# A change to a kernel

A Trainium2 kernel in Tile for eight cores. Each change is traced through the code before it is run; then its result is given, and at the end why.

## The inputs

From the reference program:

~~~python
D_MODEL = 1024
BATCH = 1
SEQ = 512
DEPTH = 1
HEAD_DIM = 64
RMS_EPS = 1e-6
DSWA_PATTERNS = ((128, 1), (512, 4), (2048, 16))
DSWA_HEADS_PER_GROUP = 4
DSWA_HEADS = len(DSWA_PATTERNS) * DSWA_HEADS_PER_GROUP
DSWA_BLOCK = 128
A_WIDTH = DSWA_HEADS * HEAD_DIM
GLA_HEADS = 4
GLA_DK = D_MODEL // 2 // GLA_HEADS
GLA_DV = D_MODEL // GLA_HEADS
GLA_GATE_RANK = 16
GLA_TAU = 16.0
GLA_CHUNK = 64
DSA_HEADS = 12
IDX_HEADS = 8
IDX_DIM = 64
IDX_TOPK = 256
DSA_QBLOCK = 128
REL_BUCKETS = 32
REL_MAX_DIST = 2048
N_BIAS_HEADS = DSWA_HEADS + DSA_HEADS
D_FF = -(-8 * D_MODEL // (3 * 256)) * 256
PLE_DIM = 256
_IN_WIDTHS = (
    A_WIDTH, A_WIDTH, A_WIDTH,
    GLA_HEADS * GLA_DK, GLA_HEADS * GLA_DK,
    GLA_HEADS * GLA_DV, GLA_HEADS * GLA_DV, GLA_GATE_RANK,
    DSA_HEADS * HEAD_DIM, HEAD_DIM, HEAD_DIM,
    IDX_HEADS * IDX_DIM, IDX_DIM, IDX_HEADS,
)
N_IN = sum(_IN_WIDTHS)
kernel_name = "hybrid_dswa_gla_dsa_gated_block"
_drawn_inputs = setup_float32
def setup_float32(seed: int = 0) -> dict:
    key = jax.random.key(0)
    ks = iter(jax.random.split(key, 32))
    def nrm(shape, scale):
        return jax.random.normal(next(ks), shape, jnp.float32) * scale
    def gain(shape):
        return 1.0 + nrm(shape, 0.05)
    D = D_MODEL
    return {
        "x": nrm((BATCH, SEQ, D), 1.0),
        "p": nrm((DEPTH, BATCH, SEQ, PLE_DIM), 1.0),
        "rel_bias": nrm((REL_BUCKETS, N_BIAS_HEADS), 0.2),
        "norm_mix": gain((DEPTH, D)),
        "w_in": nrm((DEPTH, D, N_IN), D ** -0.5),
        "qn_a": gain((DEPTH, HEAD_DIM)),
        "kn_a": gain((DEPTH, HEAD_DIM)),
        "qn_c": gain((DEPTH, HEAD_DIM)),
        "kn_c": gain((DEPTH, HEAD_DIM)),
        "w_alpha2": nrm((DEPTH, GLA_GATE_RANK, GLA_HEADS * GLA_DK), GLA_GATE_RANK ** -0.5),
        "b_alpha": nrm((DEPTH, GLA_HEADS * GLA_DK), 0.1),
        "gla_norm": gain((DEPTH, GLA_DV)),
        "w_out_a": nrm((DEPTH, DSWA_HEADS_PER_GROUP * HEAD_DIM, D), (DSWA_HEADS_PER_GROUP * HEAD_DIM) ** -0.5),
        "w_out_b": nrm((DEPTH, GLA_HEADS * GLA_DV, D), (GLA_HEADS * GLA_DV) ** -0.5),
        "w_out_c": nrm((DEPTH, DSA_HEADS * HEAD_DIM, D), (DSA_HEADS * HEAD_DIM) ** -0.5),
        "w_gate": nrm((DEPTH, D, 3 * D), D ** -0.5),
        "b_gate": nrm((DEPTH, 3 * D), 0.1),
        "w_o": nrm((DEPTH, D, D), D ** -0.5),
        "norm_ffn": gain((DEPTH, D)),
        "w_ffn_gate": nrm((DEPTH, D, D_FF), D ** -0.5),
        "w_ffn_up": nrm((DEPTH, D, D_FF), D ** -0.5),
        "w_ffn_down": nrm((DEPTH, D_FF, D), D_FF ** -0.5),
        "norm_ple": gain((DEPTH, D)),
        "w_ple_gate": nrm((DEPTH, D, D), D ** -0.5),
        "w_ple_proj": nrm((DEPTH, PLE_DIM, D), PLE_DIM ** -0.5),
    }
def setup_float32(seed=0):
    import zlib
    import numpy as np
    out = dict(_drawn_inputs(seed))
    spreads = {}
    factors = {'qn_a': 8.0,
     'kn_a': 8.0,
     'qn_c': 8.0,
     'kn_c': 8.0,
     'b_alpha': 3.862,
     'gla_norm': 3.583,
     'b_gate': 4.271,
     'norm_ple': 22.812,
     'rel_bias': 4.822}
    for name, (base, spread) in spreads.items():
        noise = np.random.default_rng([zlib.crc32(name.encode()), seed]).standard_normal(out[name].shape)
        drawn = base * np.exp(spread * noise) if base else spread * noise
        out[name] = __import__('jax').numpy.asarray(drawn.astype(out[name].dtype))
    for name, factor in factors.items():
        out[name] = (out[name] * factor).astype(out[name].dtype)
    return out
def setup_inputs():
    return {k: jnp.asarray(v).astype(jnp.bfloat16) for k, v in setup_float32(0).items()}
~~~

## The kernel

This version passes the check below. Parts that the changes do not touch are left out, as marked.

~~~python
import math
import ml_dtypes
import numpy as np
import concourse.bass as bass
from concourse import mybir
BF = mybir.dt.bfloat16
F32 = mybir.dt.float32
AF = mybir.ActivationFunctionType
ALU = mybir.AluOpType
AX = mybir.AxisListType
NEG = -1e30
GROUPS = [list(range(8))]
EPS = 1e-6
# ... lines 14 to 41 left out
def kernel(tc, ins, outs):
    nc = tc.nc
    out = outs[0]
    V, S, P, T, Y = nc.vector, nc.scalar, nc.gpsimd, nc.tensor, nc.sync
# ... lines 46 to 63 left out
    with contextlib.ExitStack() as es:
        W = es.enter_context(tc.tile_pool(name="w", bufs=1))
        R8 = es.enter_context(tc.tile_pool(name="r8", bufs=8))
        R = es.enter_context(tc.tile_pool(name="r", bufs=2))
        PS = es.enter_context(tc.tile_pool(name="ps", bufs=6, space=bass.MemoryType.PSUM))
        PT = es.enter_context(tc.tile_pool(name="pt", bufs=2, space=bass.MemoryType.PSUM))
# ... lines 70 to 76 left out
        def wt(shape, name, dt=BF):
            return W.tile(shape, dt, name=name, tag=TAGS.get(name, name))
        def at(shape, name, dt=BF):
            if name in B1:
                return R8.tile(shape, dt, name=name, tag="b1")
            if name in B2:
                return R.tile(shape, dt, name=name, tag="rst")
            return W.tile(shape, dt, name=name, tag=TAGS.get(name, name))
        def ps(name="ps"):
            return PS.tile([128, 512], F32, name=name, tag="ps")
        def pst(name="pst"):
            return PT.tile([128, 1024], BF, name=name, tag="pt")
        def psq_(name):
            return PT.tile([128, 512], F32, name=name, tag="pt")
        dma_log = []
        hold = []
        def wdma(out, in_):
            d = Y.dma_start(out=out, in_=in_)
            for e in hold:
                tc.add_manual_dep(d.ins, e.ins.name, mybir.DependencyInfo(mybir.DependencyClass.Sync, mybir.DependencyReason.DATA), reason="behind the exchange")
# ... lines 97 to 101 left out
            for e, sz in reversed(dma_log[:-1]):
                ahead += sz
                if ahead >= 4 * 65536 * 2:
                    tc.add_manual_dep(d.ins, e.ins.name, mybir.DependencyInfo(mybir.DependencyClass.Sync, mybir.DependencyReason.DATA), reason="bounded queue")
# ... lines 106 to 109 left out
        S.dma_start(out=cst[:], in_=c_cst[:, :])
        idb, jb, gm = cst[:, 0:128], cst[:, 128:256], cst[:, 256:384]
        gcol = wt([128, 3, 8], "gcol")
        S.dma_start(out=gcol[:, 0, :], in_=bass.AP(ins["norm_mix"], 0, [[1, 128], [128, 8]]))
# ... lines 114 to 128 left out
        colb = wt([128, 16], "colb")
# ... lines 130 to 136 left out
        wb = wab[:, 0:4096].rearrange("p (j k n) -> p j k n", j=4, k=8)
        wa = wab[:, 4096:8704].rearrange("p (k t s) -> p k t s", k=8, t=9)
        def wload(tile_, src, kk_, step):
            v = src.rearrange("(k p) n -> p k n", p=128)
            for k in range(0, kk_, step):
                wdma(tile_[:, k:k + step], v[:, k:k + step])
        ones = wt([128, 128], "ones")
        P.memset(ones[:], 1.0)
        onesf = wt([64, 128], "onesf", F32)
        P.memset(onesf[:], 1.0)
        mhalf = wt([128, 1], "mhalf", F32)
# ... lines 148 to 157 left out
        P.tensor_scalar(out=id2[:], in0=idb[:], scalar1=2.0, scalar2=None, op0=ALU.mult)
        iib = wt([128, 2, 128], "iib")
        P.memset(iib[:], 0.0)
        jj = wt([64, 128], "jj", F32)
        def rsqrt(out_ap, in_ap, n, scale, parts, eng=None):
            tmp = R.tile([128, 16], F32, name="rsm", tag="rsm")
            if eng is None:
                S.activation(tmp[0:parts, 0:n], in_ap, AF.Copy, scale=scale)
                P.tensor_scalar(out=tmp[0:parts, 0:n], in0=tmp[0:parts, 0:n], scalar1=EPS, scalar2=None, op0=ALU.add)
                P.tensor_tensor(out=out_ap, in0=tmp[0:parts, 0:n], in1=mhalf[0:parts, :].to_broadcast([parts, n]), op=ALU.pow)
            else:
                eng.tensor_scalar(out=tmp[0:parts, 0:n], in0=in_ap, scalar1=scale, scalar2=EPS, op0=ALU.mult, op1=ALU.add)
                P.tensor_tensor(out=out_ap, in0=tmp[0:parts, 0:n], in1=mhalf[0:parts, :].to_broadcast([parts, n]), op=ALU.pow)
        def row_bcast(rs, n, name, eng=None):
            dg = R.tile([64, 4, 64], F32, name="dg_" + name, tag="dg")
            (eng or P).tensor_tensor(out=dg[:, 0:n, :], in0=iif[0:64, :].unsqueeze(1).to_broadcast([64, n, 64]), in1=rs.unsqueeze(2).to_broadcast([64, n, 64]), op=ALU.mult)
            pb = ps("pbc_" + name)
            T.matmul(pb[:, 0:64 * n], onesf[:], dg[:, 0:n, :], start=True, stop=True)
            return pb
        man = tc.manual_schedule(engines={mybir.EngineType.PE, mybir.EngineType.DVE, mybir.EngineType.Activation, mybir.EngineType.Pool, mybir.EngineType.SP})
        es.enter_context(man)
        ptx = pst("pt_xo")
# ... lines 180 to 183 left out
        S.activation(junk[:], xo[:], AF.Square, accum_out=sso[:])
# ... lines 185 to 187 left out
        for h in range(2):
            sl = slice(4 * h, 4 * h + 4)
            V.tensor_tensor(out=xgf[:, sl], in0=ptxv[:, sl], in1=gcol[:, 0, sl].unsqueeze(2).to_broadcast([128, 4, 64]), op=ALU.mult)
            S.copy(uo[:, sl, 0, :], xgf[:, sl])
# ... lines 192 to 200 left out
        def col(src, off, dst_p, c, dims, n):
            P.dma_start(out=colb[dst_p:dst_p + n, c:c + 1], in_=bass.AP(src, off, dims + [[1, 1]]))
        two = [[0, 2], [1, 64]]
        col(ins["b_alpha"], ghh * 128, 0, 6, [[1, 128]], 128)
        col(ins["kn_c"], 0, 0, 1, [[1, 64]], 64)
        def proj_own(dst, col0, m, rev=True):
            for k in range(8):
                for s in range(2):
                    T.matmul(dst, wc[:, k, col0:col0 + m], uo[:, k, s, :] if rev else uo[:, k, s, ::-1], start=(k == 0 and s == 0), stop=(k == 7 and s == 1))
# ... lines 210 to 214 left out
        S.copy(rsbI[:], pbi[:, 0:64])
        xoT = at([128, 8, 64], "xoT")
        S.copy(xoT[:], ptxv)
        ikf = at([128, 64], "ikf", F32)
        V.tensor_tensor(out=ikf[:], in0=pki[:, 0:64], in1=rsbI[:], op=ALU.mult)
        mI = at([128, 2, 64], "mI")
        V.tensor_copy(mI[:, 0, :], ikf[:])
        V.tensor_tensor(out=mI[:, 1, :], in0=ikf[:], in1=mI[:, 0, :], op=ALU.subtract)
        xgn = xgf[:, :, ::-1]
        uo1 = at([128, 8, 64], "uo1")
        V.tensor_tensor(out=uo1[:], in0=xgn, in1=rsbI[:].unsqueeze(1).to_broadcast([128, 8, 64]), op=ALU.mult)
        rs2 = at([64, 1], "rs2", F32)
        V.scalar_tensor_tensor(out=rs2[:], in0=rso[:], scalar=1.0 / 64, in1=rso[:], op0=ALU.mult, op1=ALU.mult)
# ... lines 228 to 242 left out
        uG = at([128, 8, 8, 64], "uG")
        alT = at([16, 8, 64], "alT")
        iqn = at([128, 2, 256], "iqn")
        S.copy(iqn[:, 0, :], pq[:, 0:256])
        alo = at([16, 64], "alo")
        alod = S.copy(alo[:], pal[0:16, 0:64])
        V.tensor_tensor(out=iqn[:, 1, :], in0=pq[:, 0:256], in1=iqn[:, 0, :], op=ALU.subtract)
        for j, off in enumerate([hh * 128 + 2304, hh * 128 + 2816, hh * 256 + pp * 128 + 3328, hh * 256 + pp * 128 + 4352]):
            if j == 1:
                hold.append(alod)
            wdma(wb[:, j], w_in[:, bass.ds(off, 128)].rearrange("(k p) n -> p k n", p=128))
# ... lines 254 to 261 left out
        rsr = at([128, 2], "rsr", F32)
        V.tensor_copy(rsr[:, 0:1], prr[:, 0:1])
        V.scalar_tensor_tensor(out=rsr[:, 1:2], in0=rsr[:, 0:1], scalar=1.0 / 64, in1=rsr[:, 0:1], op0=ALU.mult, op1=ALU.mult)
        uTR = at([128, 8, 768], "uTR")
        uT = uTR[:, :, 0:512]
        uR = uTR[:, :, 512:768].rearrange("p k (f t) -> p k f t", f=2)
        colf = wt([128, 16], "colf", F32)
        nba = at([128, 1], "nba", F32)
        with tc.collective(replica_groups=GROUPS, shared_outs=[ika[:], uG[:], alT[:]], sems=3) as cc:
            sems = cc.sems
            incs = [cc.remote_dma_broadcast_einops(ika[:].rearrange("p r s c -> p r (s c)"), mI[:].rearrange("p s c -> p (s c)"), remote_sem=sems[0], repeat="R p f -> S p R f"),
                    cc.remote_dma_broadcast_einops(uG[:].rearrange("p r k c -> p r (k c)"), uo1[:].rearrange("p k c -> p (k c)"), remote_sem=sems[1], repeat="R p f -> S p R f")]
            incs.append(cc.remote_dma_broadcast_einops(alT[:], alo[:], remote_sem=sems[2], repeat="R p f -> S p R f"))
            col(ins["qn_c"], 0, 0, 0, two, 128)
            for i, t_ in enumerate([ika, uG, alT]):
                cc.wait_inc(sems[i], incs[i], acquire=[t_[:]])
# ... lines 278 to 286 left out
        V.tensor_scalar(out=acc[:, 0, :], in0=rls[0], scalar1=iws[:, 0:1], scalar2=None, op0=ALU.mult)
        V.scalar_tensor_tensor(out=acc[:, 1, :], in0=rls[1], scalar=iws[:, 1:2], in1=acc[:, 0, :], op0=ALU.mult, op1=ALU.add)
        V.scalar_tensor_tensor(out=acc[:, 0, :], in0=rls[2], scalar=iws[:, 2:3], in1=acc[:, 1, :], op0=ALU.mult, op1=ALU.add)
        V.scalar_tensor_tensor(out=acc[:, 1, :], in0=rls[3], scalar=iws[:, 3:4], in1=acc[:, 0, :], op0=ALU.mult, op1=ALU.add)
        def proj_hi(dst, col0, m, rev=True):
            for k in range(8):
                T.matmul(dst, wc[:, k, col0:col0 + m], uo[:, k, 0, :] if rev else uo[:, k, 0, ::-1], start=(k == 0), stop=(k == 7))
        pk = ps("pk")
        proj_hi(pk[0:64, 0:64], 768, 64, rev=False)
        proj_hi(pk[0:64, 64:128], 832, 64, rev=False)
        tabs = at([16, TW], "tabs")
        def table(j, pb):
            n = min(512, TW - 512 * j)
            T.matmul(pb[0:16, 0:n], rb[:], oh[:, 512 * j:512 * j + n], start=True, stop=True)
            S.copy(tabs[:, 512 * j:512 * j + n], pb[0:16, 0:n])
# ... lines 302 to 304 left out
        def proj_q(k0, k1):
            for k in range(k0, k1):
                T.matmul(pbq[:], wb[:, 0, k, :], uG[:, :, k, :], start=(k == 0), stop=(k == 7))
# ... lines 308 to 312 left out
        V.tensor_tensor(out=score[:], in0=pss_[:, 0:256], in1=cm[:], op=ALU.add)
# ... lines 314 to 316 left out
        P.tensor_copy(colf[:, 6:7], colb[:, 6:7])
        P.tensor_scalar(out=nba[:], in0=colb[:, 6:7], scalar1=-1.0, scalar2=None, op0=ALU.mult)
        P.tensor_copy(colf[:, 1:2], colb[:, 1:2])
        kg = at([64, 64], "kg", F32)
        S.activation(kg[:], pk[0:64, 0:64], AF.Copy, scale=colf[0:64, 1:2])
        pssk = psq_("pssk")
# ... lines 323 to 326 left out
        S.activation(zab, pz[:], AF.Abs, bias=colf[:, 6:7])
        S.activation(zab, zab, AF.Exp, scale=-1.0)
        S.activation(zmn, pz[:], AF.Relu, bias=nba[:, 0:1], scale=-1.0)
        def copy_uT(k):
            P.tensor_copy(uT[:, k:k + 2, :].rearrange("p k (r c) -> p k r c", r=8), uG[:, :, k:k + 2, :].rearrange("p r k c -> p k r c"))
# ... lines 332 to 334 left out
        S.activation(zab, zab, AF.Ln, bias=1.0)
        P.tensor_tensor(out=rsk[:], in0=rsk[:], in1=rso[:], op=ALU.mult)
        dgk = R.tile([64, 4, 64], F32, name="dg_k", tag="dg")
        P.tensor_tensor(out=dgk[:, 0:1, :], in0=iif[0:64, :].unsqueeze(1).to_broadcast([64, 1, 64]), in1=rsk[:].unsqueeze(2).to_broadcast([64, 1, 64]), op=ALU.mult)
        P.tensor_scalar(out=colf[:, 0:1], in0=colb[:, 0:1], scalar1=0.125, scalar2=None, op0=ALU.mult)
        P.tensor_tensor(out=zmn, in0=zmn, in1=zab, op=ALU.add)
# ... lines 341 to 345 left out
        def top(r0, r1, *between):
            between = list(between)
            for r in range(r0, r1):
# ... lines 349 to 351 left out
                if r < 15:
                    nxt = work[:, r % 2, :]
                    V.match_replace(out=nxt, in_to_replace=vals[:, 8 * r + 1:8 * r + 9], in_values=cur[0], imm_value=-3e38)
                    cur[0] = nxt
                if between:
# ... lines 357 to 372 stand in the diff
        def ycol(src, off, dst_p, c, dims, n):
            Y.dma_start(out=colb[dst_p:dst_p + n, c:c + 1], in_=bass.AP(src, off, dims + [[1, 1]]))
        wa_order = list(enumerate([0, 1, 2, 5, 4, 7, 8, 3, 6]))
        for d, t in wa_order[:7]:
            load_wa(d, t)
        for k in range(0, 8, 4):
            wdma(wc[:, k:k + 4, 0:768], wc_src[:, k:k + 4, 0:768])
            if k == 0:
                Y.dma_start(out=tabd[:], in_=tabs[:])
        for d, t in wa_order[7:]:
            load_wa(d, t)
# ... lines 384 to 396 stand in the diff
        biasA = at([128, 2, 768], "biasA")
        for r in range(2):
            Y.dma_start(out=biasA[:, r, 0:512], in_=tab_ap(TC0 + 1 - r, [[4, 128], [1, 512]]))
            for g in range(2):
                Y.dma_start(out=biasA[:, r, 512 + 128 * g:640 + 128 * g], in_=tab_ap((1 + g) * TW + TC1 + 256 * g, [[1, 128], [1, 128]]))
        wg = wt([128, 8, 384], "wg")
        wg_src = ins["w_gate"][0][:, bass.ds(pid * 384, 384)].rearrange("(k p) n -> p k n", p=128)
        for k in range(0, 8, 2):
            wdma(wg[:, k:k + 2], wg_src[:, k:k + 2])
        Y.dma_start(out=colb[:, 7:10], in_=bass.AP(ins["b_gate"], pid * 384, [[1, 128], [128, 3]]))
        Y.dma_start(out=gcol[:, 1, :], in_=bass.AP(ins["norm_ffn"], 0, [[1, 128], [128, 8]]))
        Y.dma_start(out=gcol[:, 2, :], in_=bass.AP(ins["norm_ple"], 0, [[1, 128], [128, 8]]))
        top(1, 5)
        V.tensor_tensor(out=mk[:, 0:64], in0=pbk_[0:64, 0:64], in1=kg[:], op=ALU.mult)
        kva = at([64, 8, 128], "kva")
        cmk = tc.collective(replica_groups=GROUPS, shared_outs=[kva[:]], sems=1)
        cck = cmk.__enter__()
        (semk,) = cck.sems
        inck = cck.remote_dma_broadcast_einops(kva[:], mk[:], remote_sem=semk, repeat="R p f -> S p R f")
        copy_uT(6)
        P.tensor_copy(uR, uT.rearrange("p k (t f) -> p k f t", f=4)[:, :, bass.ds(gpp * 2, 2), :])
        bcum = bpack[:, 2, :]
        V.tensor_tensor_scan(out=bcum, data0=scm[:], data1=zmn, initial=0.0, op0=ALU.mult, op1=ALU.add)
        ep = bpack[:, 3, :]
        en = bpack[:, 4, :]
        S.activation(en, bcum, AF.Exp, scale=1.0 / 16)
        S.activation(ep, bcum, AF.Exp, scale=-1.0 / 16)
# ... lines 424 to 426 left out
        V.tensor_tensor(out=kin[:], in0=pbk[:], in1=en, op=ALU.mult)
        V.scalar_tensor_tensor(out=qin[:], in0=pbq[:], scalar=128 ** -0.5, in1=ep, op0=ALU.mult, op1=ALU.mult)
        top(7, 11)
        vB = at([128, 4, 128], "vB")
        pv = ps("pbv")
        for a in range(4):
            for k in range(8):
                T.matmul(pv[:, a * 128:(a + 1) * 128], uT[:, k, a * 128:(a + 1) * 128], wb[:, 2, k, :], start=(k == 0), stop=(k == 7))
        th = bpack[:, 2, :]
        S.activation(th, pr[:], AF.Tanh, scale=0.5)
        S.copy(vB[:], pv[:].rearrange("p (a d) -> p a d", a=4))
        prb = at([128, 512], "prb")
        S.copy(prb[:], pr[:])
        kend = at([128, 8, 64], "kend")
        P.tensor_tensor(out=kend[:], in0=kin[:].rearrange("p (n c) -> p n c", n=8), in1=ep[:, 63::64].unsqueeze(2).to_broadcast([128, 8, 64]), op=ALU.mult)
        P.tensor_scalar(out=colf[:, 2:3], in0=colb[:, 2:3], scalar1=0.125, scalar2=None, op0=ALU.mult)
        P.tensor_copy(colf[:, 3:4], colb[:, 3:4])
        P.tensor_scalar(out=colf[:, 5:6], in0=colb[:, 5:6], scalar1=0.5, scalar2=None, op0=ALU.mult)
        pA = [ps("pA0"), None]
        sqA = at([128, 14, 64], "sqA")
        vA = at([128, 8, 64], "vA")
        ssA = at([128, 14], "ssA", F32)
# ... lines 449 to 457 stand in the diff
        def norm_A(t0, t1, tmp):
            n = t1 - t0
            P.tensor_tensor(out=rA[:, t0:t1], in0=tmp[:, 0:n], in1=mhalf[:].to_broadcast([128, n]), op=ALU.pow)
        def ssum_A(t0, t1):
            n = t1 - t0
            V.tensor_reduce(out=ssA[:, t0:t1], in_=sqA[:, t0:t1], axis=AX.X, op=ALU.add)
            tmp = tmA[:, t0:t1]
            V.tensor_scalar(out=tmp[:, 0:n], in0=ssA[:, t0:t1], scalar1=1.0 / 64, scalar2=EPS, op0=ALU.mult, op1=ALU.add)
# ... lines 466 to 472 stand in the diff
        pA[1] = ps("pA1")
        kendT = at([128, 4, 128], "kendT")
# ... lines 475 to 507 stand in the diff
                sl = slice(64 * e, 64 * e + 64)
                T.matmul(psq[sl, t:t + 1], sqq[sl, t * 64:(t + 1) * 64], ones[sl, 0:1], start=True, stop=True)
# ... lines 510 to 529 stand in the diff
            a, b = n // 2, n % 2
            if n == 0:
                V.tensor_copy(stf[:, 0, :], pkv[0][:, 0:128])
            else:
                V.scalar_tensor_tensor(out=stf[:, n, :], in0=stf[:, n - 1, :], scalar=ep[:, 64 * n + 63:64 * n + 64], in1=pkv[b][:, a * 128:(a + 1) * 128], op0=ALU.mult, op1=ALU.add)
        top(15, 16)
        mB = at([128, 8, 66], "mB")
        sqo = at([128, 512], "sqo")
        rB = at([128, 8, 66], "rB")
        rG = at([128, 8, 3, 64], "rG")
# ... lines 540 to 558 stand in the diff
        mn = at([128, 129], "mn", F32)
        V.tensor_tensor(out=mn[:], in0=vals[:], in1=oth[:, 128::-1], op=ALU.min)
        thr = at([128, 1], "thr", F32)
# ... lines 562 to 588 stand in the diff
        nmC = at([128, 6], "nmC", F32)
# ... lines 590 to 596 stand in the diff
            if t % 3 == 0:
                poCs[t // 3] = ps("poC")
            poC = poCs[t // 3]
            pt = pst("pt_pC")
            for j in range(4):
                T.transpose(pt[:, j * 128:(j + 1) * 128], pCs[t][:, j * 128:(j + 1) * 128], idb[:])
            pTC = R.tile([128, 512], BF, name="pTC", tag="pTC")
            cp(pTC[:], pt[:, 0:512])
            return lambda: [T.matmul(poC[:, (t % 3) * 64:(t % 3) * 64 + 64], pTC[:, j * 128:(j + 1) * 128], vC[:, j, :], start=(j == 0), stop=(j == 3)) for j in range(4)]
        oCrs = {}
        def c_fin(g):
# ... lines 608 to 611 left out
            V.tensor_tensor(out=oCrs[g][:], in0=poCs[g][:, 0:192].rearrange("p (t d) -> p t d", t=3), in1=lr[:].unsqueeze(2).to_broadcast([128, 3, 64]), op=ALU.mult)
        def c_tr(g):
            gs = slice(3 * g, 3 * g + 3)
            pt = pst("pt_oC")
            for t in range(3):
                T.transpose(pt[0:64, t * 128:(t + 1) * 128], oCrs[g][:, t, :], idb[:])
            ptv = pt[0:64, 0:384].rearrange("p (t e q) -> p t e q", t=3, e=2)
            V.tensor_copy(oC[0:64, gs, :], ptv[:, :, 0, ::-1])
            S.copy(oC[64:128, gs, :], ptv[:, :, 1, ::-1])
        mG = at([128, 8, 3, 64], "mG")
        pgts = {}
        def gate_mm(j, k0, k1):
            if j not in pgts:
                pgts[j] = ps("pgate")
            for k in range(k0, k1):
                T.matmul(pgts[j][:], wg[:, k, 128 * j:128 * j + 128], uG[:, :, k, :], start=(k == 0), stop=(k == 7))
        def gate_fin(j):
            S.activation(mG[:, :, j, :], pgts[j][:].rearrange("p (s c) -> p s c", s=8), AF.Tanh, bias=colf[:, 7 + j:8 + j], scale=0.5)
# ... lines 630 to 633 left out
        def a_soft(r):
            pg0 = pg0s[r]
            L = R.tile([128, 768], F32, name="LA", tag="LA")
            nm = R.tile([128, 2], F32, name="nmA", tag="nmA")
            V.tensor_tensor_reduce(out=L[:, 0:512], in0=pg0[:], in1=biasA[:, r, 0:512], scale=-1.0, scalar=3e38, op0=ALU.add, op1=ALU.min, accum_out=nm[:, 0:1])
            V.tensor_tensor_reduce(out=L[:, 512:768], in0=pg12[:, r * 256:(r + 1) * 256], in1=biasA[:, r, 512:768], scale=-1.0, scalar=nm[:, 0:1], op0=ALU.add, op1=ALU.min, accum_out=nm[:, 1:2])
            pAx = at([128, 768], "pAx%d" % r)
            S.activation(pAx[:], L[:], AF.Exp, bias=nm[:, 1:2], scale=-1.0, accum_out=lA[:, r:r + 1])
            pAs.append(pAx)
        def a_out(r, cp):
            pt = pst("pt_pA")
            for j in range(6):
                T.transpose(pt[:, j * 128:(j + 1) * 128], pAs[r][:, j * 128:(j + 1) * 128], idb[:])
            pTA = R.tile([128, 768], BF, name="pTA", tag="pTA")
            cp(pTA[:], pt[:, 0:768])
            vi = [0, 1, 2, 3, 4 + 2 * r, 5 + 2 * r]
            return lambda: [T.matmul(poA[:, r * 64:r * 64 + 64], pTA[:, j * 128:(j + 1) * 128], vA[:, vi[j], :], start=(j == 0), stop=(j == 5)) for j in range(6)]
# ... lines 651 to 654 left out
            for f in range(f0, f1):
                for k in range(kn):
                    T.matmul(pys[j][:, f * 64:(f + 1) * 64], w_[:, k, f * 128:(f + 1) * 128], o_[:, k, :], start=(k == 0), stop=(k == kn - 1))
        def y_gate(j):
            g = at([128, 8, 64], "yg%d" % j)
# ... lines 660 to 665 stand in the diff
            T.transpose(ptq[:, r * 128:(r + 1) * 128], nA[:, 5 * r:5 * r + 2, :], jb[:])
# ... lines 667 to 686 stand in the diff
            T.matmul(pg0s[r][:], qkA[0:64, r * 128:(r + 1) * 128], qkB[:], start=True, stop=True)
        a_log(0)
        pg12 = ps("pg12")
        for r in range(2):
            rs_ = slice(r * 128, r * 128 + 128)
# ... lines 692 to 699 stand in the diff
            for b in range(2):
# ... lines 701 to 766 stand in the diff
        V.tensor_reduce(out=ssB[:], in_=rBv[0:64, :, :, 64:66], axis=AX.XY, op=ALU.add)
        rsB = at([64, 4], "rsB", F32)
        rsqrt(rsB[:], ssB[:], 4, 1.0 / 256, 64, V)
        c_fin(1)
        dgB = R.tile([64, 4, 64], F32, name="dg_B", tag="dg")
        V.tensor_tensor(out=dgB[:], in0=iif[0:64, :].unsqueeze(1).to_broadcast([64, 4, 64]), in1=rsB[:].unsqueeze(2).to_broadcast([64, 4, 64]), op=ALU.mult)
        c_tr(1)
        pbB = ps("pbc_B")
        T.matmul(pbB[:, 0:256], onesf[:], dgB[:], start=True, stop=True)
# ... lines 776 to 779 left out
        cc.wait_inc(semA, incA, acquire=[rcA[:]])
        cc.wait_inc(semG, incG, acquire=[rG[:]])
        cm_.__exit__(None, None, None)
        wo = wt([128, 8, 1024], "wo")
        wload(wo, ins["w_o"][0], 8, 2)
        wf = wt([128, 2, 8, 352], "wf")
        for j, nm_ in enumerate(["w_ffn_gate", "w_ffn_up"]):
            wload(wf[:, j], ins[nm_][0][:, bass.ds(pid * 352, 352)], 8, 4)
        wfd = wt([128, 3, 1024], "wfd")
        wload(wfd, ins["w_ffn_down"][0][bass.ds(pid * 352, 256), :], 2, 2)
        wdma(wfd[0:96, 2, :], ins["w_ffn_down"][0][bass.ds(pid * 352 + 256, 96), :])
# ... lines 791 to 793 left out
        for h in range(4):
            S.copy(oA[64 * (h % 2):64 * (h % 2) + 64, h // 2, :].rearrange("p (t e r) -> p t e r", e=2, r=2), rAv[:, h])
        ygb = y_gate(1)
        y_mm(0, woa, oA, 2, 0, 8)
        yga = y_gate(0)
        GAB = at([128, 8, 64], "GAB")
        V.tensor_tensor(out=GAB[:], in0=yga[:], in1=ygb[:], op=ALU.add)
        GT = at([128, 8, 64], "GT")
        ygc = at([128, 8, 64], "yg2")
        for h in range(2):
# ... lines 804 to 808 left out
            V.scalar_tensor_tensor(out=ygc[:, sl], in0=rGv[:, 16 + 4 * h:20 + 4 * h, :], scalar=1.0, in1=pyc[:, 0:256].rearrange("p (s c) -> p s c", s=4), op0=ALU.add, op1=ALU.mult)
            V.tensor_tensor(out=GT[:, sl], in0=GAB[:, sl], in1=ygc[:, sl], op=ALU.add)
# ... lines 811 to 813 left out
        for k0 in (0, 4):
            for f in range(8):
                for k in range(k0, k0 + 4):
                    T.matmul(phs[f // 4][:, (f % 4) * 64:(f % 4) * 64 + 64], wo[:, k, f * 128:(f + 1) * 128], GT[:, k, :], start=False, stop=(k == 7 and f % 4 == 3))
        hT = at([128, 8, 64], "hT", F32)
        def row_stats(sq, nm_, scale, fill=None):
# ... lines 820 to 825 left out
            V.scalar_tensor_tensor(out=dg[:, 0, :], in0=iif[0:64, :], scalar=scale, in1=rs[:].to_broadcast([64, 64]), op0=ALU.mult, op1=ALU.mult)
            if fill is not None:
                fill()
            pb = ps("pbc_" + nm_)
            T.matmul(pb[:, 0:64], onesf[:], dg[:, 0, :], start=True, stop=True)
            return pb
        def warm(n):
            pw_ = ps("pwarm")
            for i in range(n):
                T.matmul(pw_[:], idb[:], scm[:], start=True, stop=True)
# ... lines 836 to 840 left out
        with tc.collective(replica_groups=GROUPS, shared_outs=[fT[0], fT[1], rsbA[:]], sems=3) as cc:
            sems = cc.sems
            incs = []
            for h in range(2):
                sl = slice(4 * h, 4 * h + 4)
                phv = phs[h][:, 0:256].rearrange("p (k c) -> p k c", k=4)
                V.scalar_tensor_tensor(out=fo[:, sl], in0=phv, scalar=0.5, in1=gcol[:, 1, sl].unsqueeze(2).to_broadcast([128, 4, 64]), op0=ALU.mult, op1=ALU.mult)
                S.activation(sqf[:, sl], phv, AF.Square, scale=0.5)
# ... lines 849 to 852 left out
            pb = row_stats(sqf, "f", 0.5, lambda: warm(5))
            rsm = at([128, 64], "rsmf", F32)
            V.tensor_copy(rsm[:], pb[:, 0:64])
            incs.append(cc.remote_dma_broadcast_einops(rsbA[:], rsm[:], remote_sem=sems[2], repeat="R p f -> S p R f"))
            cc.wait_inc(sems[0], incs[0], acquire=[fT[0]])
            cc.wait_inc(sems[1], incs[1], acquire=[fT[1]])
            cc.wait_inc(sems[2], incs[2], acquire=[rsbA[:]])
# ... lines 860 to 864 left out
        for m in range(3):
# ... lines 866 to 870 left out
            if m == 0:
                wple = wt([128, 10, 1024], "wple")
                hold.append(zi)
                wload(wple, ins["w_ple_proj"][0], 2, 2)
                wload(wple[:, 2:10], ins["w_ple_gate"][0], 8, 2)
# ... lines 876 to 879 left out
            V.scalar_tensor_tensor(out=z[0:mw, :], in0=tf[0:mw, :], scalar=1.0, in1=z[0:mw, :], op0=ALU.add, op1=ALU.mult)
# ... lines 881 to 898 left out
        with tc.collective(replica_groups=GROUPS, shared_outs=[mrD[:, 1, 512 * a:512 * b] for a, b in pieces], sems=3) as cc:
            sems = cc.sems
            incs = []
            for i, (a, b) in enumerate(pieces):
# ... lines 903 to 908 left out
                for f in range(a, b):
                    src = pds[f][:].rearrange("p (s c) -> p s c", s=8)
                    V.tensor_copy(mDs[i][:, 0:4, f - a, :], src[:, 0:4])
                    S.copy(mDs[i][:, 4:8, f - a, :], src[:, 4:8])
                incs.append(cc.remote_dma_broadcast_einops(rDs[i].rearrange(flat), mDs[i].rearrange(flat), remote_sem=sems[i], rearrange="R p S f -> S p R f"))
            pt = pst("pt_p")
            for k in range(2):
                T.transpose(pt[:, k * 64:(k + 1) * 64], po[:, k * 128:(k + 1) * 128], idb[0:64, 0:64])
            S.copy(pT[:], pt[:, 0:128].rearrange("p (k c) -> p k c", k=2))
            for i in range(3):
                cc.wait_inc(sems[i], incs[i], acquire=[mrD[:, 1, 512 * pieces[i][0]:512 * pieces[i][1]]])
        def sum_piece(i):
# ... lines 921 to 923 left out
            for s in range(8):
                T.matmul(pr2[:, 0:64 * n], idb[:], rDs[i][:, s, :, :], start=(s == 0), stop=(s == 7))
            V.tensor_tensor(out=h2[:, a:b], in0=pr2[:, 0:64 * n].rearrange("p (k c) -> p k c", k=n), in1=hT[:, a:b], op=ALU.add)
            V.tensor_tensor(out=eo[:, a:b], in0=h2[:, a:b], in1=gcol[:, 2, a:b].unsqueeze(2).to_broadcast([128, n, 64]), op=ALU.mult)
# ... lines 928 to 939 left out
        S.activation(prs[:], ppr[:].rearrange("p (k c) -> p k c", k=8), AF.Copy, scale=0.5)
        for h in range(2):
            pzs.append(ps("pz2"))
            T.matmul(pzs[h][:, 0:256], zer[:], eo[:, 0:3, :].rearrange("p k c -> p (k c)")[:, 0:64].unsqueeze(1).to_broadcast([128, 4, 64]), start=True, stop=False)
# ... lines 944 to 954 left out
        for i, (a, b) in enumerate(outs_):
# ... lines 956 to 962 left out
            V.tensor_tensor(out=t2, in0=pzs[a // 4][:, c0:c0 + 64 * n].rearrange("p (k c) -> p k c", k=n), in1=rse[:].unsqueeze(1).to_broadcast([128, n, 64]), op=ALU.mult)
            S.activation(t2, t2, AF.Tanh)
        with tc.collective(replica_groups=GROUPS, shared_outs=[oAll[:, 1024 * a:1024 * b] for a, b in outs_], sems=3) as cc:
            sems = cc.sems
            incs = []
            for i, (a, b) in enumerate(outs_):
# ... lines 969 to 973 left out
                pt = pst("pt_o")
# ... lines 975 to 978 left out
            for i, (a, b) in enumerate(outs_):
                cc.wait_inc(sems[i], incs[i], acquire=[oAll[:, 1024 * a:1024 * b]])
        for i, (a, b) in enumerate(outs_):
            Y.dma_start(out=out[0][:, 128 * a:128 * b].rearrange("(s p) d -> p s d", p=64), in_=oAs[i])
~~~

## The check

Each version is built for the chip and then run in the instruction-level simulator with its race detector on. The run must end, and the outputs must be finite and agree with the reference within bounds. A version can fail by a data race, a semaphore race, a deadlock, NaN or inf, wrong values, a read of memory that it has not written, or a refusal by the build. The simulator fills memory that was never written with NaN and refuses most reads of bytes that still belong to an earlier tile. Tile gives a tile its slot at its first write; tiles of one tag take their slots in the order in which the code first writes them, while other ready work may be reordered; a deadlock over slots is found when the kernel is built. The race detector takes semaphore waits and drains, with what follows from them, as order. Queue order serves between TensorE's matmuls and transposes, except in the row-tile case below; on another engine it does not order a compute instruction's write after an earlier compute instruction's read, whatever the distance. It also counts as data races, when nothing orders them, two engines on one PSUM bank and 32-partition quadrant, reads included; two matmuls from different row tiles of one tiling mode into one bank and quadrant; and two Pool instructions in which different Q7 cores both read or both write the same 16 partitions, the cores being counted from each operand's start partition. A wait on an engine's compute instruction covers its earlier compute instructions. Most reads of SBUF or PSUM bytes last written under another tensor's name are refused, padding included.

## Change 1, to the kernel above

~~~diff
--- before.py
+++ after.py
@@ -357,16 +357,26 @@
                     between.pop(0)()
         top(0, 1, lambda: V.memset(vals[:, 0:1], 3e38), lambda: V.tensor_tensor(out=mk[:, 64:128], in0=pk[0:64, 64:128], in1=rsbI[0:64, :], op=ALU.mult))
         proj_q(2, 8)
-        for j in range(2):
-            table(j, psq_("pb"))
         pbk_ = ps("pbc_k")
-        T.matmul(pbk_[:, 0:64], onesf[:], dgk[:, 0:1, :], start=True, stop=True)
-        for j in range(2, 5):
-            table(j, psq_("pb"))
         tabd = DR.tile([16, TW], BF, name="tabd")
         td = tabd[:]
         def tab_ap(off, dims):
             return bass.AP(td.tensor, off + td.offset, dims)
+        def proj_all(dst, lhs, k0, k1):
+            for k in range(k0, k1):
+                T.matmul(dst, lhs(k), uG[:, :, k, :], start=(k == 0), stop=(k == 7))
+        pbk = ps("pbk")
+        proj_all(pbk[:], lambda k: wb[:, 1, k, :], 0, 4)
+        table(0, psq_("pb"))
+        table(1, psq_("pb"))
+        proj_all(pbk[:], lambda k: wb[:, 1, k, :], 4, 8)
+        T.matmul(pbk_[:, 0:64], onesf[:], dgk[:, 0:1, :], start=True, stop=True)
+        table(2, psq_("pb"))
+        pr = ps("pbr")
+        proj_all(pr[:], lambda k: wb[:, 3, k, :], 0, 4)
+        table(3, psq_("pb"))
+        table(4, psq_("pb"))
+        proj_all(pr[:], lambda k: wb[:, 3, k, :], 4, 8)
         wa_src = w_in[:, 0:2304].rearrange("(k p) (t s) -> p k t s", p=128, s=256)
         def load_wa(d, t):
             wdma(wa[:, :, d, :], wa_src[:, :, t, bass.ds(hh * 64, 64)])
@@ -384,13 +394,6 @@
         ycol(ins["qn_a"], 0, 0, 2, two, 128)
         ycol(ins["kn_a"], 0, 0, 3, two, 128)
         ycol(ins["gla_norm"], pp * 128, 0, 5, [[1, 128]], 128)
-        def proj_all(dst, lhs):
-            for k in range(8):
-                T.matmul(dst, lhs(k), uG[:, :, k, :], start=(k == 0), stop=(k == 7))
-        pbk = ps("pbk")
-        proj_all(pbk[:], lambda k: wb[:, 1, k, :])
-        pr = ps("pbr")
-        proj_all(pr[:], lambda k: wb[:, 3, k, :])
         biasC = at([128, 6, 512], "biasC")
         for e in range(2):
             Y.dma_start(out=biasC[64 * e:64 * e + 64], in_=tab_ap((3 + e) * TW + TCC, [[1, 64], [2 * TW, 6], [1, 512]]))
@@ -449,9 +452,9 @@
         rA = at([128, 14], "rA", F32)
         nA = at([128, 14, 64], "nA")
         tmA = at([128, 14], "tmA", F32)
-        def proj_A(r, d0, d1):
-            for k in range(8):
-                T.matmul(pA[r][:, 64 * d0:64 * d1], uR[:, k, r, :], wa[:, k, d0:d1, :], start=(k == 0), stop=(k == 7))
+        def proj_A(r, k0, k1):
+            for k in range(k0, k1):
+                T.matmul(pA[r][:, 0:448], uR[:, k, r, :], wa[:, k, 0:7, :], start=(k == 0), stop=(k == 7))
         def sq_A(r):
             S.activation(sqA[:, 5 * r:5 * r + 5, :], pA[r][:, 0:320].rearrange("p (t d) -> p t d", t=5), AF.Square)
             S.copy(vA[:, 4 + 2 * r:6 + 2 * r, :], pA[r][:, 320:448].rearrange("p (t d) -> p t d", t=2))
@@ -466,7 +469,7 @@
             norm_A(t0, t1, tmp)
         def nrm(r):
             V.tensor_tensor(out=nA[:, 5 * r:5 * r + 5, :], in0=pA[r][:, 0:320].rearrange("p (t d) -> p t d", t=5), in1=rA[:, 5 * r:5 * r + 5].unsqueeze(2).to_broadcast([128, 5, 64]), op=ALU.mult)
-        proj_A(0, 0, 7)
+        proj_A(0, 0, 8)
         patt = ps("patt")
         for a in range(4):
             T.matmul(patt[:, a * 128:(a + 1) * 128], kin[:, a * 128:(a + 1) * 128], qin[:, a * 128:(a + 1) * 128], start=True, stop=True)
@@ -475,33 +478,21 @@
         pt = pst("pt_ke")
         for a in range(4):
             T.transpose(pt[:, a * 128:(a + 1) * 128], kend[:, 2 * a:2 * a + 2, :], idb[:])
-        proj_A(1, 0, 7)
+        pcq = psq_("pcq")
+        for t in range(6):
+            proj_hi(pcq[:, t * 64:(t + 1) * 64], t * 128, 128)
+        proj_A(1, 0, 4)
         sq_A(0)
+        ssum_A(0, 5)
         S.copy(kendT[:], pt[:, 0:512].rearrange("p (a d) -> p a d", a=4))
         attT = at([128, 4, 128], "attT")
         S.copy(attT[:], patt[:].rearrange("p (a d) -> p a d", a=4))
-        sq_A(1)
-        S.activation(th, th, AF.Copy, bias=1.0)
-        pcq = psq_("pcq")
-        for t in range(6):
-            proj_hi(pcq[:, t * 64:(t + 1) * 64], t * 128, 128)
-        pkv = [ps("pkv0"), ps("pkv1")]
-        for n in range(7):
-            a, b = n // 2, n % 2
-            T.matmul(pkv[b][:, a * 128:(a + 1) * 128], kendT[64 * b:64 * b + 64, a, :], vB[64 * b:64 * b + 64, a, :], start=True, stop=True)
         sqq = at([128, 384], "sqq")
         S.activation(sqq[:], pcq[:, 0:384], AF.Square)
         qT2 = at([64, 6, 2, 64], "qT2")
         for e in range(2):
             sl = slice(64 * e, 64 * e + 64)
             S.activation(qT2[:, :, e, :], pcq[sl, 0:384].rearrange("p (t q) -> p t q", t=6), AF.Copy, scale=colf[sl, 0:1])
-        P.tensor_tensor(out=attT[:], in0=attT[:], in1=gm[:].unsqueeze(1).to_broadcast([128, 4, 128]), op=ALU.mult)
-        pA4 = ps("pA4")
-        pA4v = pA4[:].rearrange("p (a t d) -> p a t d", a=4, t=2)
-        def proj_A4(a):
-            for k in range(8):
-                T.matmul(pA4[:, a * 128:(a + 1) * 128], uT[:, k, a * 128:(a + 1) * 128], wa[:, k, 7:9, :], start=(k == 0), stop=(k == 7))
-        proj_A4(0)
         psq = psq_("pssq")
         for t in range(6):
             for e in range(2):
@@ -510,20 +501,46 @@
         rsq = at([128, 6], "rsq", F32)
         rsm_q = R.tile([128, 16], F32, name="rsm", tag="rsm")
         S.activation(rsm_q[:, 0:6], psq[:, 0:6], AF.Copy, scale=rsr[:, 1:2])
-        for a in range(1, 4):
-            proj_A4(a)
-        ssum_A(0, 5)
+        P.tensor_scalar(out=rsm_q[:, 0:6], in0=rsm_q[:, 0:6], scalar1=EPS, scalar2=None, op0=ALU.add)
+        P.tensor_tensor(out=rsq[:], in0=rsm_q[:, 0:6], in1=mhalf[:].to_broadcast([128, 6]), op=ALU.pow)
+        P.tensor_scalar(out=rsq[:], in0=rsq[:], scalar1=rsr[:, 0:1], scalar2=None, op0=ALU.mult)
+        proj_A(1, 4, 8)
+        sq_A(1)
+        S.activation(th, th, AF.Copy, bias=1.0)
+        pkv = [ps("pkv0"), ps("pkv1")]
+        for n in range(7):
+            a, b = n // 2, n % 2
+            T.matmul(pkv[b][:, a * 128:(a + 1) * 128], kendT[64 * b:64 * b + 64, a, :], vB[64 * b:64 * b + 64, a, :], start=True, stop=True)
+        cck.wait_inc(semk, inck, acquire=[kva[:]])
+        cmk.__exit__(None, None, None)
+        kT = kva[:, :, 0:64]
+        LC = at([128, 6, 512], "LC", F32)
+        vC = at([128, 4, 64], "vC")
+        def add_C(t):
+            P.tensor_tensor(out=LC[:, t, :], in0=LC[:, t, :], in1=biasC[:, t, :], op=ALU.add)
+        def logits_C(t):
+            pl = psq_("plC")
+            T.matmul(pl[:], qT2[:, t, :, :], kT, start=True, stop=True)
+            S.activation(LC[:, t, :], pl[:], AF.Copy, scale=rsq[:, t:t + 1])
+            add_C(t)
+        logits_C(0)
+        logits_C(1)
+        pA4 = ps("pA4")
+        pA4v = pA4[:].rearrange("p (a t d) -> p a t d", a=4, t=2)
+        def proj_A4(a):
+            for k in range(8):
+                T.matmul(pA4[:, a * 128:(a + 1) * 128], uT[:, k, a * 128:(a + 1) * 128], wa[:, k, 7:9, :], start=(k == 0), stop=(k == 7))
+        proj_A4(0)
+        proj_A4(1)
+        logits_C(2)
+        proj_A4(2)
+        proj_A4(3)
         top(11, 15)
         nrm(0)
         ssum_A(5, 10)
-        P.tensor_scalar(out=rsm_q[:, 0:6], in0=rsm_q[:, 0:6], scalar1=EPS, scalar2=None, op0=ALU.add)
-        P.tensor_tensor(out=rsq[:], in0=rsm_q[:, 0:6], in1=mhalf[:].to_broadcast([128, 6]), op=ALU.pow)
-        P.tensor_scalar(out=rsq[:], in0=rsq[:], scalar1=rsr[:, 0:1], scalar2=None, op0=ALU.mult)
         S.activation(sqA[:, 10:14, :], pA4v[:, :, 0, :], AF.Square)
         S.copy(vA[:, 0:4, :], pA4v[:, :, 1, :])
         sr = bpack[:, 4, :]
-        cck.wait_inc(semk, inck, acquire=[kva[:]])
-        cmk.__exit__(None, None, None)
         stf = bpack[:, 0:2, :].rearrange("p a c -> p (a c)")[:, 0:896].rearrange("p (n d) -> p n d", n=7)
         stb = at([128, 7, 128], "stb")
         def st_step(n):
@@ -540,19 +557,6 @@
         rcA = at([64, 8, 32], "rcA")
         mA = at([64, 8, 2, 16], "mA")
         P.memset(mB[64:128, :, 64:66], 0.0)
-        kT = kva[:, :, 0:64]
-        LC = at([128, 6, 512], "LC", F32)
-        vC = at([128, 4, 64], "vC")
-        def add_C(t):
-            P.tensor_tensor(out=LC[:, t, :], in0=LC[:, t, :], in1=biasC[:, t, :], op=ALU.add)
-        def logits_C(t):
-            pl = psq_("plC")
-            T.matmul(pl[:], qT2[:, t, :, :], kT, start=True, stop=True)
-            S.activation(LC[:, t, :], pl[:], AF.Copy, scale=rsq[:, t:t + 1])
-            add_C(t)
-        logits_C(0)
-        logits_C(1)
-        P.tensor_tensor(out=sr, in0=th, in1=prb[:], op=ALU.mult)
         oth = at([128, 129], "oth", F32)
         V.tensor_copy(oth[0:64, :], vals[64:128, :])
         V.tensor_copy(oth[64:128, :], vals[0:64, :])
@@ -562,27 +566,16 @@
         V.tensor_reduce(out=thr[:], in_=mn[:], axis=AX.X, op=ALU.max)
         selm = at([128, 256], "selm")
         V.tensor_scalar(out=selm[:], in0=score[:], scalar1=thr[:, 0:1], scalar2=NEG, op0=ALU.is_lt, op1=ALU.mult)
-        nrm(1)
         pm = ps("pmask")
         for hf in range(2):
             T.matmul(pm[:, 256 * hf:256 * hf + 256], iib[:, hf, :], selm[:], start=True, stop=True)
         pmS = at([128, 512], "pmS")
-        S.copy(pmS[:], pm[:])
-        st_step(0)
-        ssum_A(10, 14)
-        st_step(1)
-        logits_C(2)
-        pt = pst("pt_v")
-        for a in range(8):
-            pb_ = 64 * (a % 2)
-            T.transpose(pt[pb_:pb_ + 64, (a // 2) * 64:(a // 2) * 64 + 64], kva[:, a, 64:128], idb[0:64, 0:64])
-        S.copy(vC[:], pt[:, 0:256].rearrange("p (a d) -> p a d", a=4))
         wob = wt([128, 8, 1024], "wob")
         wload(wob, ins["w_out_b"][0], 8, 2)
+        woa = wt([128, 2, 1024], "woa")
+        wload(woa, ins["w_out_a"][0], 2, 2)
         woc = wt([128, 6, 1024], "woc")
         wload(woc, ins["w_out_c"][0], 6, 2)
-        woa = wt([128, 2, 1024], "woa")
-        wload(woa, ins["w_out_a"][0], 2, 2)
         po = wt([64, 256], "po")
         Y.dma_start(out=po[:], in_=ins["p"][0][0][bass.ds(pid * 64, 64), :])
         oC = at([128, 6, 64], "oC")
@@ -590,7 +583,7 @@
         lC = at([128, 6], "lC", F32)
         pCs, poCs = {}, {}
         def c_soft(t):
-            V.tensor_tensor_reduce(out=LC[:, t, :], in0=LC[:, t, :], in1=pmS[:], scale=-1.0, scalar=3e38, op0=ALU.add, op1=ALU.min, accum_out=nmC[:, t:t + 1])
+            V.tensor_tensor_reduce(out=LC[:, t, :], in0=LC[:, t, :], in1=(pm if t < 3 else pmS)[:], scale=-1.0, scalar=3e38, op0=ALU.add, op1=ALU.min, accum_out=nmC[:, t:t + 1])
             pCs[t] = biasC[:, t, :]
             S.activation(pCs[t], LC[:, t, :], AF.Exp, bias=nmC[:, t:t + 1], scale=-1.0, accum_out=lC[:, t:t + 1])
         def c_out(t, cp):
@@ -660,6 +653,12 @@
             for h in range(2):
                 V.scalar_tensor_tensor(out=g[:, 4 * h:4 * h + 4], in0=rGv[:, 8 * j + 4 * h:8 * j + 4 * h + 4, :], scalar=1.0, in1=pys[j][:, 256 * h:256 * h + 256].rearrange("p (s c) -> p s c", s=4), op0=ALU.add, op1=ALU.mult)
             return g
+        def log_soft(t):
+            pl = psq_("plC")
+            T.matmul(pl[:], qT2[:, t, :, :], kT, start=True, stop=True)
+            V.scalar_tensor_tensor(out=LC[:, t, :], in0=pl[:], scalar=rsq[:, t:t + 1], in1=biasC[:, t, :], op0=ALU.mult, op1=ALU.add)
+            c_soft(t)
+        nrm(1)
         c_soft(0)
         ptq = pst("pt_aq")
         for r in range(2):
@@ -667,20 +666,33 @@
             for i, n, m_ in ((1, 2, jb), (2, 3, idb), (3, 4, idb)):
                 T.transpose(ptq[64:128, 256 * i + r * 128:256 * i + 128 + r * 128], nA[:, 5 * r + n, :], m_[:])
         S.activation(qkA[:, 0:256], ptq[:, 0:256], AF.Copy, scale=colf[:, 2:3])
+        c_soft(1)
+        pt = pst("pt_v")
+        for a in range(8):
+            pb_ = 64 * (a % 2)
+            T.transpose(pt[pb_:pb_ + 64, (a // 2) * 64:(a // 2) * 64 + 64], kva[:, a, 64:128], idb[0:64, 0:64])
         S.activation(qkA[64:128, 256:512], ptq[64:128, 256:512], AF.Copy, scale=colf[64:128, 2:3])
         S.activation(qkA[64:128, 512:1024], ptq[64:128, 512:1024], AF.Copy, scale=colf[64:128, 3:4])
+        S.copy(vC[:], pt[:, 0:256].rearrange("p (a d) -> p a d", a=4))
+        ssum_A(10, 14)
+        P.tensor_tensor(out=attT[:], in0=attT[:], in1=gm[:].unsqueeze(1).to_broadcast([128, 4, 128]), op=ALU.mult)
+        gate_mm(0, 0, 4)
+        st_step(0)
+        st_step(1)
+        c_soft(2)
+        st_step(2)
+        S.copy(pmS[:], pm[:])
         V.tensor_tensor(out=nA[:, 10:14, :], in0=pA4v[:, :, 0, :], in1=rA[:, 10:14].unsqueeze(2).to_broadcast([128, 4, 64]), op=ALU.mult)
-        st_step(2)
-        c_soft(1)
+        o0 = c_out(0, V.tensor_copy)
+        gate_mm(0, 4, 8)
+        st_step(3)
         ptk = pst("pt_ak")
         for a in range(4):
             T.transpose(ptk[0:64, a * 128:(a + 1) * 128], nA[:, 10 + a, :], idb[:])
         V.tensor_scalar(out=qkB[:], in0=ptk[0:64, 0:512], scalar1=colf[0:64, 3:4], scalar2=None, op0=ALU.mult)
-        for n in range(3, 7):
-            st_step(n)
-            if n == 4:
-                c_soft(2)
-        S.copy(stb[:], stf)
+        gate_fin(0)
+        o0()
+        st_step(4)
         pg0s = {}
         def a_log(r):
             pg0s[r] = ps("pg0")
@@ -692,8 +704,22 @@
             T.matmul(pg12[:, r * 256:r * 256 + 128], qkA[64:128, rs_], qkA[64:128, 768 + r * 128:896 + r * 128], start=True, stop=True)
             T.matmul(pg12[:, r * 256 + 128:r * 256 + 256], qkA[64:128, 256 + r * 128:384 + r * 128], qkA[64:128, 512 + r * 128:640 + r * 128], start=True, stop=True)
         a_log(1)
-        o0 = c_out(0, V.tensor_copy)
         a_soft(0)
+        o1 = c_out(1, V.tensor_copy)
+        a_soft(1)
+        gate_mm(1, 0, 2)
+        o1()
+        st_step(5)
+        st_step(6)
+        S.copy(stb[:], stf)
+        o2 = c_out(2, V.tensor_copy)
+        P.tensor_tensor(out=sr, in0=th, in1=prb[:], op=ALU.mult)
+        P.tensor_scalar(out=colf[:, 7:10], in0=colb[:, 7:10], scalar1=0.5, scalar2=None, op0=ALU.mult)
+        gate_mm(1, 2, 4)
+        log_soft(3)
+        o2()
+        poA = ps("poA")
+        x0 = a_out(0, S.copy)
         poT = ps("poT")
         for a in range(4):
             T.matmul(poT[:, a * 128:(a + 1) * 128], vB[:, a, :], attT[:, a, :], start=True, stop=False)
@@ -701,66 +727,47 @@
                 n = 2 * a + b
                 if n >= 1:
                     T.matmul(poT[:, n * 64:(n + 1) * 64], stb[:, n - 1, :], qin[:, n * 64:(n + 1) * 64], start=False, stop=(b == 1))
-        gate_mm(0, 0, 8)
         S.activation(sqo[:], poT[:], AF.Square)
-        logits_C(3)
-        gate_mm(1, 0, 2)
-        o0()
-        a_soft(1)
+        log_soft(4)
+        x0()
+        x1 = a_out(1, V.tensor_copy)
         pso = psq_("psso")
         for s in range(8):
             T.matmul(pso[0:64, s:s + 1], sqo[:, 64 * s:64 * s + 64], ones[:, 0:1], start=True, stop=True)
-        logits_C(4)
+        V.scalar_tensor_tensor(out=mB[:, :, 0:64], in0=poT[:].rearrange("p (s c) -> p s c", s=8), scalar=colf[:, 5:6], in1=sr.rearrange("p (s c) -> p s c", s=8), op0=ALU.mult, op1=ALU.mult)
         V.tensor_copy(mB[0:64, :, 64], pso[0:64, 0:8])
         V.tensor_tensor(out=mB[0:64, :, 65], in0=pso[0:64, 0:8], in1=mB[0:64, :, 64], op=ALU.subtract)
-        V.scalar_tensor_tensor(out=mB[:, :, 0:64], in0=poT[:].rearrange("p (s c) -> p s c", s=8), scalar=colf[:, 5:6], in1=sr.rearrange("p (s c) -> p s c", s=8), op0=ALU.mult, op1=ALU.mult)
-        P.tensor_scalar(out=colf[:, 7:10], in0=colb[:, 7:10], scalar1=0.5, scalar2=None, op0=ALU.mult)
         cm_ = tc.collective(replica_groups=GROUPS, shared_outs=[rB[:], rG[:], rcA[:]], sems=3)
         cc = cm_.__enter__()
         semB, semG, semA = cc.sems
         incB = cc.remote_dma_broadcast_einops(rB[:], mB[:], remote_sem=semB, rearrange="R p S f -> S p R f")
-        gate_mm(1, 2, 4)
-        x0 = a_out(0, S.copy)
-        poA = ps("poA")
-        gate_fin(0)
-        o1 = c_out(1, V.tensor_copy)
-        x0()
-        gate_mm(1, 4, 5)
-        x1 = a_out(1, V.tensor_copy)
-        o1()
-        c_soft(3)
-        logits_C(5)
-        gate_mm(1, 5, 6)
         x1()
         lrA = at([128, 2], "lrA", F32)
         V.reciprocal(lrA[:], lA[:])
         oAr = at([128, 2, 64], "oAr")
         V.tensor_tensor(out=oAr[:], in0=poA[:, 0:128].rearrange("p (r d) -> p r d", r=2), in1=lrA[:].unsqueeze(2).to_broadcast([128, 2, 64]), op=ALU.mult)
-        o2 = c_out(2, V.tensor_copy)
+        gate_mm(1, 4, 6)
         ptoA = pst("pt_oA")
         for r in range(2):
             T.transpose(ptoA[0:64, r * 128:(r + 1) * 128], oAr[:, r, :], jb[:])
         V.tensor_copy(mA[:], ptoA[0:64, 0:256].rearrange("p (r s t) -> p s r t", r=2, s=8))
         incA = cc.remote_dma_broadcast_einops(rcA[:], mA[:].rearrange("p s r t -> p s (r t)"), remote_sem=semA, rearrange="R p S f -> S p R f")
-        c_soft(4)
-        c_soft(5)
-        o2()
         gate_mm(1, 6, 8)
         gate_fin(1)
+        log_soft(5)
         o3 = c_out(3, V.tensor_copy)
-        gate_mm(2, 0, 2)
+        gate_mm(2, 0, 3)
         o3()
         c_fin(0)
-        gate_mm(2, 2, 4)
         o4 = c_out(4, V.tensor_copy)
-        gate_mm(2, 4, 6)
+        gate_mm(2, 3, 5)
         o4()
-        o5 = c_out(5, V.tensor_copy)
-        gate_mm(2, 6, 8)
+        gate_mm(2, 5, 8)
         gate_fin(2)
         incG = cc.remote_dma_broadcast_einops(rG[:].rearrange("p s j c -> p s (j c)"), mG[:].rearrange("p s j c -> p s (j c)"), remote_sem=semG, rearrange="R p S f -> S p R f")
+        o5 = c_out(5, V.tensor_copy)
+        c_tr(0)
         o5()
-        c_tr(0)
         cc.wait_inc(semB, incB, acquire=[rB[:]])
         ssB = at([64, 4], "ssB", F32)
         rBv = rB[:].rearrange("p (h e) f -> p h e f", e=2)
~~~

### Trace

1. Hunks in order.
- Hunk 1: the tables, the `pbk_` matmul and the `pbk`/`pr` projections are interleaved; `proj_all` gains `k0, k1`. Tags "ps" and "pt".
- Hunk 2: the old `proj_all` and its calls go.
- Hunk 3: `proj_A` splits over k instead of d.
- Hunk 4: call `proj_A(0, 0, 8)`.
- Hunk 5: `pcq` moves ahead of `proj_A(1, 0, 4)`; `ssum_A(0, 5)` moves up; the `attT` mask and `proj_A4` leave.
- Hunk 6: the Pool chain for `rsq`, the `kva` wait, `LC`, `vC` and `logits_C(0..2)` move ahead of or among `proj_A4`.
- Hunk 7: the old logits and the `sr` product go.
- Hunk 8: `nrm(1)`, the `pmS` copy, steps and `pt_v` leave; `woa` loads before `woc`.
- Hunk 9: `c_soft` reads `pm` for t < 3.
- Hunk 10: `log_soft` is new; `nrm(1)` arrives.
- Hunk 11: `pt_v`, `ssum_A(10, 14)`, the `attT` mask, `gate_mm(0)`, `pmS`, `c_out(0)`, `gate_fin(0)`, `o0()` and the state steps are placed.
- Hunk 12: the tail is reordered; `sr` and `colf[:, 7:10]` are computed after `c_out(2)`, and the rest of the gates follows.

2. Hunk 1, accumulation. `proj_all(pbk[:], ..., 0, 4)` gives k=0 with start, k=1, 2, 3 without; the second call gives k=4 to k=7, with stop at 7. Between the halves come table matmuls in "pt" banks and `pbk_` in its own "ps" bank. A start clears bits only over its own 2 KiB bank, as the Trainium skill's PSUM page states, and two live tiles never share a bank. The partial sums of `pbk` and `pr` survive. `tabd` is still declared before `out=tabd[:]`.

3. Hunks 3 to 5, `proj_A`. Columns are 7*64 = 448 fp32, or 1792 bytes, under one bank. `proj_A(0, 0, 8)` runs k=0..7 whole; `proj_A(1, 0, 4)` and `proj_A(1, 4, 8)` hold the group open while `psq` writes another bank. The reader `sq_A(1)` stands after the second half. In the `psq` loop e=0 uses rows 0-63 and outputs 0-63, e=1 rows 64-127 and outputs 64-127, so the row tiles meet in no quadrant.

4. "pt" slots (two). Order of first writes: `pt_ke`, `pcq`, `pssq`, plC 0, 1, 2, `pt_aq`, `pt_v`, `pt_pC`, `pt_ak`. `pssq` needs `pt_ke` free: `S.copy(kendT[:], ...)` precedes the Scalar copies of `pcq` and needs nothing later. plC 0 needs `pcq` free: the two `qT2` activations. plC 1 needs `pssq` free: the `rsm_q` activation. plC 2 needs plC 0 free, which is the first write of `LC`. Could that write wait on something behind plC 2 on the tensor queue? Only if the slot of `LC` belongs to a tile with an access that is, or waits on, work behind plC 2, such as `proj_A4(2)` or `(3)`. `LC` is 6*512*4 = 12288 bytes and `uTR` is 8*768*2 = 12288 bytes, and both may pass through `TAGS`. The table is in lines left out; no finding can rest on it.

5. "ps" slots (six). At `pm`: `pA1`, `pkv0`, `pkv1`, `pA4`, `pm`, with `pA0` freed by `nrm(0)`: five. `pgate` 0 makes six until `nrm(1)`, already emitted on Vector. At `o0()`: `pA4` is freed by the `nA[:, 10:14, :]` product, `pm` by `c_soft(2)` and the `pmS` copy. At `a_log(1)`: `pkv0`, `pkv1`, `poC`, `pg0`, `pg12`, `pg0` again, six, provided `gate_fin(0)` has released `pgate` 0, and it stands earlier. Then `a_soft(0)` and `a_soft(1)` free three before `pgate` 1. Later `poT` and `poA` find `pkv` freed by `st_step(6)`. No cycle over slots appears here.

6. Hunk 9 operands. `in1=(pm if t < 3 else pmS)[:]`: `LC` is SBUF, `pm` PSUM, one PSUM tensor input, legal on Vector. The Scalar copy `S.copy(pmS[:], pm[:])` and the Vector reads touch one tile, and Tile orders a pair of engines on one bank. `pmS` is written before `log_soft(3)` reads it through `c_soft(3)`.

7. Hunk 10. `log_soft`: `in0=pl[:]` PSUM, `scalar=rsq[:, t:t + 1]` fp32, `in1=biasC[:, t, :]` SBUF; it computes what copy-with-scale plus add did. `pCs[t] = biasC[:, t, :]` overwrites the bias only in the later exponential.

8. Moved values. `rA` for `nrm(0)` comes from `ssum_A(0, 5)`, for `nrm(1)` from `ssum_A(5, 10)`, for `nA[:, 10:14, :]` from `ssum_A(10, 14)`; all precede. `attT` is masked before `poT`; `sr` is written before `mB`; `stb` is copied after `st_step(6)` and before `poT`. Each has its writer ahead.

9. The column `colf[:, 7:10]`. Is it written before each gate reads it? The reader is `S.activation(mG[:, :, j, :], pgts[j]..., AF.Tanh, bias=colf[:, 7 + j:8 + j], scale=0.5)`. For j=0 that is `colf[:, 7:8]`. The writer is `P.tensor_scalar(out=colf[:, 7:10], in0=colb[:, 7:10], scalar1=0.5, ...)`.
In the old order the writer stood just before the collective and `gate_fin(0)` after `x0 = a_out(0, S.copy)`: write, then read. In the new order hunk 11 puts `gate_fin(0)` between the `qkB` product and `o0()`. Then come `st_step(4)`, `a_log(0)`, `pg12`, `a_log(1)`, `a_soft(0)`, `o1`, `a_soft(1)`, `gate_mm(1, 0, 2)`, steps 5 and 6, `stb`, `o2`, `sr`, and only then the writer. The read is now first.

10. Does some other instruction fill `colf[:, 7:8]`? Printed writes to `colf` name columns 6, 1, 0, 2, 3, 5 and 7:10. The DMA `Y.dma_start(out=colb[:, 7:10], ...)` fills `colb`, the bf16 tile, another tensor. `colf` is `wt([128, 16], "colf", F32)`, with no memset printed. Dependencies follow code order, so Tile makes the Pool write wait for the Scalar read as a write after a read; it does not turn the order round. Every schedule therefore gives gate 0 a bias of 128 unwritten fp32 words, NaN in the simulator. `gate_fin(1)` and `gate_fin(2)` stand after the writer and are sound.

11. Remaining places. `woa` before `woc` on the sync queue touches only loads, with their readers after. `o1()`, `o2()` use `poC` of group 0, begun in `o0()`; `o3()` starts the second. `c_tr(0)` follows `c_fin(0)`. `incG` follows `gate_fin(2)`, so all three `mG` slices exist.

12. Weighing. The one certain fault is step 9: `gate_fin(0)` reads `colf[:, 7:8]` before its only printed writer, on every schedule. The possible slot cycle of step 4 depends on an unseen table and ranks below it. The NaN would spread through `mG` and `rG`, but the unwritten read itself is met first. The forecast is a read of memory that was never written.

Verdict before the run: it reads memory that it has not written, or goes out of bounds (chance of passing: 4 in 100).

### Result

The version read memory that it had not written, or went out of bounds.

~~~text
concourse.bass_interp.WorkerFailure: Worker process crashed during simulation: 1 (exit code 1), 2 (exit code 1), 3 (exit code 1), 4 (exit code 1), 5 (exit code 1), 6 (exit code 1), 7 (exit code 1), 8 (exit code 1)
Worker 1 raised RuntimeError: Attempt to read data for sbuf tensor colf_380 (id: 48) accessed memory that's uninitialized
(The other workers' errors are in this exception's `raised`, and on stderr.)
~~~

## Trying a fix

Step 9 found this fault. The message's `colf_380` is the tile `colf`, whose column 7 serves `gate_fin(0)` as bias before the Pool product fills columns 7:10. That product must precede the first gate; its source `colb[:, 7:10]` is loaded long before, so the reordered gates can stay.

~~~diff
--- before.py
+++ after.py
@@ -677,4 +677,5 @@
         ssum_A(10, 14)
         P.tensor_tensor(out=attT[:], in0=attT[:], in1=gm[:].unsqueeze(1).to_broadcast([128, 4, 128]), op=ALU.mult)
+        P.tensor_scalar(out=colf[:, 7:10], in0=colb[:, 7:10], scalar1=0.5, scalar2=None, op0=ALU.mult)
         gate_mm(0, 0, 4)
         st_step(0)
@@ -715,5 +716,4 @@
         o2 = c_out(2, V.tensor_copy)
         P.tensor_tensor(out=sr, in0=th, in1=prb[:], op=ALU.mult)
-        P.tensor_scalar(out=colf[:, 7:10], in0=colb[:, 7:10], scalar1=0.5, scalar2=None, op0=ALU.mult)
         gate_mm(1, 2, 4)
         log_soft(3)
~~~

The product now stands after the `attT` mask and before all three `gate_fin` calls, so each bias column is written first. It needs no new tile or slot; Pool only waits there for a small load already issued on the sync queue. The remaining risk is a second fault that the crash hid: the reordered tail was not reached. Passing is more likely than not. Chance of passing: 83 in 100.

The patched version passed the check.

The run confirms the cure: the product now precedes all three `gate_fin` calls, and no second fault showed (the patched version was not run on a chip). It only gives up the late place of one small Pool product; the reordered gates, projections and logits stay. The place is earlier than the read needs: anywhere ahead of `gate_fin(0)` in the code would put the write first. The slot order of `LC`, left open in the forecast, built and ran. No other printed place needs mending.

## Why change 1 failed

Tile takes dependencies in code order: a read waits for the writes that stand before it, not for later ones, and a later write is ordered behind the read. This comes from the code order and agrees with the message. Before the change the product stood ahead of the collective, and so ahead of `gate_fin(0)`. A chip would be harmed too (not run): the bias would be whatever bytes lay there, so gate 0 could not be relied on.

The trace in hindsight. The forecast was right, and steps 9 and 10 decided it.

Step 1 lists twelve hunks, but the diff has thirteen: its "Hunk 12" covers the last two. Step 2 is false where it puts `pbk_` between the halves of a projection: that matmul stands after the second half of `pbk` and before the first half of `pr`. Its finding holds, since only table matmuls in "pt" banks come between the halves. The row in step 4 is true as far as it goes: it stops at `pt_ak`, while further `pt_pC`, `plC`, `pt_pA`, `psso`, `pt_oA` and `pt_oC` tiles follow unexamined.

Step 4 left the slot of `LC` open on the unprinted `TAGS`. The patched version keeps that order and passes, so no build deadlock lies there.

To carry over. When a change moves a consumer such as `gate_fin(0)` ahead, or a writer such as the Pool product back, find the writer of each operand the consumer takes, small bias columns included, and check that the writer still stands earlier in the code.
